# Gated mixing, retention, memory attention and product-key experts for one layer

A Trainium2 kernel in Tile, and a series of changes to it. Each change is traced through the code, then its result is given.

Two Python generators, `main` and `gathers`, emit instructions in turn, chosen by the smaller of two cost clocks. `front` streams weight tiles through the `w` ring, accumulates eight matmuls into an `mm` bank, and hands the bank to post functions that run step by step through `step_all`. Expert rows for the row tiles in `GT` are fetched by indirect DMA into `gbuf`: `u` rows are reduced on VectorE against `x2g`, and `v` rows are combined by TensorE in two `cb` banks. The row tiles in `DT` write their gates to `gsc` through `gs` in the single `big` slot, and `dense` later runs all experts over them with each operand split into two float32r parts. Semaphores come from the tracked accesses, and each tag of a pool has a fixed number of slots that its tiles take at their first write.

## The inputs

The reference program's inputs, by name, type and shape:

~~~text
x_prompt: float32 [1, 1024, 1024]
x_sample: float32 [8, 8, 1024]
mem_prompt: float32 [1, 256, 1024]
cache_mem_k: float32 [1, 8, 256, 4, 256]
cache_mem_v: float32 [1, 8, 256, 4, 256]
state_ret: float32 [1, 8, 4, 128, 128]
w_in: float32 [1, 1024, 3072]
w_s: float32 [1, 4, 128, 128]
b_s: float32 [1, 4, 128]
gate_ln_g: float32 [1, 4, 128]
gate_ln_b: float32 [1, 4, 128]
ret_gn_g: float32 [1, 4, 128]
ret_gn_b: float32 [1, 4, 128]
w_o: float32 [1, 1024, 1024]
ln1_g: float32 [1, 1024]
ln1_b: float32 [1, 1024]
ca_wq: float32 [1, 1024, 1024]
ca_wk: float32 [1, 1024, 1024]
ca_wv: float32 [1, 1024, 1024]
ca_wo: float32 [1, 1024, 1024]
ln2_g: float32 [1, 1024]
ln2_b: float32 [1, 1024]
peer_wq: float32 [1, 1024, 2048]
peer_subkeys: float32 [1, 8, 2, 128, 128]
peer_u: float32 [1, 16384, 1024]
peer_v: float32 [1, 16384, 1024]
ln3_g: float32 [1, 1024]
ln3_b: float32 [1, 1024]
~~~

## The kernel

This version passes the check below.

~~~python
from contextlib import ExitStack
import numpy as np
import concourse.bass as bass
import concourse.tile as tile
from concourse import mybir
from concourse._compat import with_exitstack
F32 = mybir.dt.float32
F32R = mybir.dt.float32r
I32 = mybir.dt.int32
U32 = mybir.dt.uint32
AF = mybir.ActivationFunctionType
ALU = mybir.AluOpType
AX = mybir.AxisListType
D = 1024
NT = 8
SMP = 8
KB = 8
QK = 2
ALPHA = 2.0 ** 0.25
EPS = 1e-5
GAM = [1.0 - 2.0 ** (-5.0 - h) for h in range(4)]
BATCHES = [[0], [1, 2], [3, 8], [4, 5], [6, 7]]
NWB = 5
NG = 6
LAG = 3
NFL = 5
GT = [0, 1, 2, 3, 8]
DT = [4, 5, 6, 7]
FB = 2
COST_G = 2.2
NEG = -3.0e38
def rows(t):
    return 64 if t == SMP else 128
C_OFF = {}
def _consts():
    f = np.float32
    i = np.arange(128, dtype=np.float64)
    cols = []
    off = [0]
    def put(name, a):
        a = np.asarray(a, np.float64).astype(f)
        full = np.zeros((128, int(np.prod(a.shape[1:]))), f)
        full[: a.shape[0]] = a.reshape(a.shape[0], -1)
        C_OFF[name] = (off[0], full.shape[1])
        off[0] += full.shape[1]
        cols.append(full)
    put("ident", np.eye(128))
    inv = (f(1.0) / (f(10000.0) ** (np.arange(64, dtype=f) / f(64)))).astype(f)
    pos = np.zeros((9, 128), f)
    for t in range(8):
        pos[t] = np.arange(128) + 128 * t
    pos[8] = 8192 + np.arange(128) % 8
    ang = (pos[:, :, None] * inv[None, None, :]).astype(f)
    global ROT
    ROT = np.ascontiguousarray(np.stack([np.cos(ang), np.sin(ang)], 2).reshape(9, 128, 128).astype(f))
    g = np.array(GAM)
    s = i[:64] % 8
    bb = i[:64] // 8
    put("qd", np.stack([g[None] ** (i[:, None] + 1), np.pad(g[None] ** (s[:, None] + 1), ((0, 64), (0, 0)))], 1))
    put("kd", np.stack([g[None] ** (127 - i[:, None]), np.pad(g[None] ** (7 - s[:, None]), ((0, 64), (0, 0)))], 1))
    m = (i[None, :] >= i[:, None])[:, None, :] * g[None, :, None] ** (-(i[:, None, None] + 1))
    put("mask", m)
    ms = ((s[None, :] >= s[:, None]) & (bb[None, :] == bb[:, None]))[:, None, :] * g[None, :, None] ** (-(s[:, None, None] + 1))
    put("mask_s", ms)
    put("tri", (i[None, :] >= i[:, None]) * 1.0)
    put("tri_s", ((s[None, :] >= s[:, None]) & (bb[None, :] == bb[:, None])) * 1.0)
    put("bm", (bb[:, None] == np.arange(8)[None]) * 1.0)
    put("iota", np.tile(np.arange(128.0)[None], (128, 1)))
    put("i16", np.tile(np.arange(16.0)[None], (128, 1)))
    return np.concatenate(cols, 1)
CONST = _consts()
class Weights:
    def __init__(self, nc, pool, seq, src):
        self.nc, self.pool, self.seq, self.src = nc, pool, seq, src
        self.tiles = {}
        self.loaded = 0
        self.done = 0
        self.load()
    def load(self):
        while self.loaded < len(self.seq) and self.loaded < self.done + NWB:
            name, c, q = self.seq[self.loaded]
            w = self.pool.tile([128, QK, 512], F32, name="w", tag="w", bufs=NWB)
            self.nc.sync.dma_start(w, self.src[name][c, q])
            self.tiles[self.loaded] = w
            self.loaded += 1
    def mm(self, i, p, lT, last):
        for k in range(KB):
            u = (KB // QK) * i + k // QK
            self.nc.tensor.matmul(p, lhsT=lT(k), rhs=self.tiles[u][:, k % QK, :], start=k == 0, stop=k == KB - 1)
            if last and k % QK == QK - 1:
                del self.tiles[u]
                self.done += 1
                self.load()
@with_exitstack
def body(ctx: ExitStack, tc: tile.TileContext, a):
    nc = tc.nc
    pg = ctx.enter_context(tc.tile_pool(name="pg", bufs=1))
    pc = ctx.enter_context(tc.tile_pool(name="pc", bufs=1, space=bass.MemoryType.PSUM))
    dr = ctx.enter_context(tc.tile_pool(name="dr", bufs=1, space=bass.MemoryType.DRAM))
    ctx.enter_context(tc.manual_schedule())
    fctx = ExitStack()
    sb = fctx.enter_context(tc.tile_pool(name="sb", bufs=1))
    ps = fctx.enter_context(tc.tile_pool(name="ps", bufs=1, space=bass.MemoryType.PSUM))
    def T(shape, tag, bufs=1, dt=F32):
        return sb.tile(shape, dt, name=tag, tag=tag, bufs=bufs)
    def TG(shape, tag, bufs=1, dt=F32):
        return pg.tile(shape, dt, name=tag, tag=tag, bufs=bufs)
    def MM():
        return ps.tile([128, 512], F32, name="mm", tag="mm", bufs=3)
    def SM():
        return ps.tile([128, 512], F32, name="sm", tag="sm", bufs=3)
    def bc(ap1d, n, P=128):
        return bass.AP(tensor=ap1d.tensor, offset=ap1d.offset, ap=[[0, P], [1, n]])
    cst = TG([128, CONST.shape[1]], "cst")
    nc.scalar.dma_start(cst, a["const"])
    def C(name, P=128):
        o, n = C_OFF[name]
        return cst[:P, o:o + n]
    ident = C("ident")
    i16 = C("i16")
    iota = C("iota")
    gsc = dr.tile([16, 128, 128, 32], F32, name="gsc")
    x2Td = {t: dr.tile([128, 8, 128], F32, name=f"x2T{t}") for t in DT}
    qdv = C("qd").rearrange("p (t h) -> p t h", t=2)
    kdv = C("kd").rearrange("p (t h) -> p t h", t=2)
    maskv = C("mask").rearrange("p (h i) -> p h i", h=4)
    maskv_s = C("mask_s").rearrange("p (h i) -> p h i", h=4)
    seq = []
    plan = []
    for bi, batch in enumerate(BATCHES):
        for name, n in (("w_in", 6), ("wk", 2), ("wv", 2), ("w_o", 2), ("wq", 2), ("wo", 2), ("pq", 4)):
            if name in ("wk", "wv") and bi:
                continue
            for c in range(n):
                plan.append((bi, name, c))
                for q in range(KB // QK):
                    seq.append((name, c, q))
    wsT = T([128, 4, 128], "wsT")
    wsS = T([64, 4, 64], "wsS")
    bsT = T([128, 4], "bsT")
    bsS = T([64, 4], "bsS")
    memkT = T([128, 8, 256], "memkT")
    memv = T([128, 2, 1024], "memv")
    S = T([128, 4, 128], "S")
    gl = T([128, 4, 512], "gl")
    diag = None
    mhalf = TG([128, 1], "mhalf")
    nc.vector.memset(mhalf, -0.5)
    def load_small():
        nc.scalar.dma_start(wsT, a["wsT"])
        nc.scalar.dma_start(wsS, a["wsS"])
        nc.scalar.dma_start(bsT, a["bsT"])
        nc.scalar.dma_start(bsS, a["bsS"])
        for j, n in enumerate(("gate_ln_g", "gate_ln_b", "ret_gn_g", "ret_gn_b")):
            nc.scalar.dma_start(gl[:, j, :], bc(a[n], 512))
        nc.vector.tensor_tensor(wsT, wsT, C("tri").unsqueeze(1).to_broadcast([128, 4, 128]), op=ALU.mult)
        nc.vector.tensor_tensor(wsS, wsS, C("tri_s", 64).unsqueeze(1).to_broadcast([64, 4, 64]), op=ALU.mult)
        nc.vector.memset(S, 0.0)
    done = {}
    st = {}
    def stats(src, P, n, tag):
        b = TG([128, 2, 6], "bn_" + tag, 2)
        w = min(n, 512)
        for j in range(n // w):
            nc.vector.bn_stats(b[:P, j, :], src[:, j * w:(j + 1) * w])
        mv = TG([128, 4], "mv_" + tag, 3)
        nc.vector.bn_aggr(mv[:P, 0:2], b[:P, :n // w, :].rearrange("p a b -> p (a b)"))
        nc.vector.tensor_scalar(mv[:P, 2:3], mv[:P, 1:2], EPS, None, op0=ALU.add)
        nc.gpsimd.tensor_tensor(mv[:P, 2:3], mv[:P, 2:3], mhalf[:P], op=ALU.pow)
        nc.vector.scalar_tensor_tensor(mv[:P, 3:4], mv[:P, 0:1], -1.0, mv[:P, 2:3], op0=ALU.mult, op1=ALU.mult)
        return mv
    def norm(out, src, mv, P):
        nc.scalar.activation(out, src, AF.Identity, bias=mv[:P, 3:4], scale=mv[:P, 2:3])
    def transposes(src, P, n):
        p = SM()
        for j in range(n):
            nc.tensor.transpose(p[:, j * P:(j + 1) * P], src[:P, j * 128:(j + 1) * 128], ident[:P, :P])
        return p
    def post_gate(t, c, p):
        P = rows(t)
        uv = T([128, 512], "g1", 3)
        nc.scalar.activation(uv[:P], p[:P], AF.Gelu_apprx_tanh)
        van = uv[:, 256:512]
        for j in range(2):
            g = 2 * c + j
            mv = stats(uv[:P, 256 + j * 128:384 + j * 128], P, 128, "g")
            norm(van[:P, j * 128:(j + 1) * 128], uv[:P, 256 + j * 128:384 + j * 128], mv, P)
        nc.vector.tensor_mul(van[:P], van[:P], gl[:P, 0, c * 256:(c + 1) * 256])
        nc.vector.tensor_add(van[:P], van[:P], gl[:P, 1, c * 256:(c + 1) * 256])
        if t == SMP:
            nc.scalar.dma_start(a["gv_out"][:, c * 256:(c + 1) * 256], van[:64])
        yield
        m = SM()
        w, b = (wsS, bsS) if t == SMP else (wsT, bsT)
        for j in range(2):
            g = 2 * c + j
            nc.tensor.matmul(m[:P, j * 128:(j + 1) * 128], lhsT=w[:, g, :], rhs=van[:P, j * 128:(j + 1) * 128],
                             start=True, stop=True)
        for j in range(2):
            g = 2 * c + j
            nc.vector.scalar_tensor_tensor(st["cat", t][:P, g * 128:(g + 1) * 128], m[:P, j * 128:(j + 1) * 128],
                                           b[:, g:g + 1], uv[:P, j * 128:(j + 1) * 128], op0=ALU.add, op1=ALU.mult)
        yield
    def post_ret(t, h, p):
        P = rows(t)
        smp = t == SMP
        kind = int(smp)
        r = T([128, 5, 128], "ret", 3)
        q, k, v, sg, kd = (r[:P, j, :] for j in range(5))
        nc.scalar.activation(v, p[:P, 256:384], AF.Copy)
        th = T([128, 128], "th", 2)
        nc.scalar.activation(th[:P], p[:P, 384:512], AF.Tanh, scale=0.5)
        co, si = st["rot", t][:P, 0:64], st["rot", t][:P, 64:128]
        tm = T([128, 2, 2, 64], "rt", 1)
        for j, dst, sc in ((0, q, qdv[:P, kind, h:h + 1]), (1, k, 128.0 ** -0.5)):
            x1 = p[:P, j * 128:j * 128 + 64]
            x2 = p[:P, j * 128 + 64:j * 128 + 128]
            stt = nc.vector.scalar_tensor_tensor
            stt(tm[:P, j, 0, :], x2, sc, si, op0=ALU.mult, op1=ALU.mult)
            stt(tm[:P, j, 1, :], x1, sc, si, op0=ALU.mult, op1=ALU.mult)
            stt(dst[:, 0:64], x1, sc, co, op0=ALU.mult, op1=ALU.mult)
            stt(dst[:, 64:128], x2, sc, co, op0=ALU.mult, op1=ALU.mult)
            nc.vector.tensor_sub(dst[:, 0:64], dst[:, 0:64], tm[:P, j, 0, :])
            nc.vector.tensor_add(dst[:, 64:128], dst[:, 64:128], tm[:P, j, 1, :])
        nc.vector.scalar_tensor_tensor(sg, th[:P], 1.0, p[:P, 384:512], op0=ALU.add, op1=ALU.mult)
        nc.scalar.activation(kd, k, AF.Copy, scale=kdv[:P, kind, h:h + 1])
        yield
        tp = SM()
        nc.tensor.transpose(tp[:, 0:P], q, ident[:P, :P])
        nc.tensor.transpose(tp[:, 128:128 + P], k, ident[:P, :P])
        qk = T([128, 2, 128], "g2", 3)
        nc.scalar.activation(qk[:, :, :P], tp[:, :256].rearrange("p (a b) -> p a b", a=2)[:, :, :P], AF.Copy)
        if smp:
            big = T([128, 4096], "big")
            S8, vm, sn = (big[:, j * 1024:(j + 1) * 1024].rearrange("p (b e) -> p b e", b=8) for j in range(3))
            dg = big[:, 3072:3648]
            nc.vector.memset(dg, 0.0)
            nc.sync.dma_start(S8, a["state"].rearrange("(b h) p e -> h p b e", h=4)[h])
            nc.vector.tensor_copy(dg.rearrange("p (b x) -> p b x", x=72)[:, :, 0:8],
                                  tp[:, :64].rearrange("p (b x) -> p b x", x=8))
            nc.vector.tensor_tensor(vm[:64], v.unsqueeze(1).to_broadcast([64, 8, 128]),
                                    C("bm", 64).unsqueeze(2).to_broadcast([64, 8, 128]), op=ALU.mult)
        yield
        ip = SM()
        nc.tensor.matmul(ip[:P, :P], lhsT=qk[:, 1, :P], rhs=qk[:, 0, :P], start=True, stop=True)
        im = T([128, 128], "im", 2)
        nc.vector.tensor_mul(im[:P, :P], ip[:P, :P], (maskv_s if smp else maskv)[:P, h, :])
        yield
        op = SM()
        nc.tensor.matmul(op[:P, :128], lhsT=im[:P, :P], rhs=v, start=True, stop=False)
        if smp:
            for b in range(8):
                nc.tensor.matmul(op[:P, :128], lhsT=dg[:, b * 64:b * 64 + 64], rhs=S8[:, b, :],
                                 start=False, stop=b == 7)
            for j in range(2):
                kv = SM()
                nc.tensor.matmul(kv, lhsT=kd, rhs=vm[:64, 4 * j:4 * j + 4, :].rearrange("p a b -> p (a b)"),
                                 start=True, stop=True)
                nc.vector.scalar_tensor_tensor(sn[:, 4 * j:4 * j + 4, :].rearrange("p a b -> p (a b)"),
                                               S8[:, 4 * j:4 * j + 4, :].rearrange("p a b -> p (a b)"), GAM[h] ** 8, kv,
                                               op0=ALU.mult, op1=ALU.add)
            nc.scalar.dma_start(a["rs_out"].rearrange("(b h) p e -> h p b e", h=4)[h], sn)
        else:
            nc.tensor.matmul(op[:P, :128], lhsT=qk[:, 0, :], rhs=S[:, h, :], start=False, stop=True)
            kv = SM()
            nc.tensor.matmul(kv[:, :128], lhsT=kd, rhs=v, start=True, stop=True)
            nc.vector.scalar_tensor_tensor(S[:, h, :], S[:, h, :], GAM[h] ** 128, kv[:, :128], op0=ALU.mult,
                                           op1=ALU.add)
            if t == NT - 1:
                nc.scalar.dma_start(a["rp_out"][h], S[:, h, :])
        mv = stats(op[:P, :128], P, 128, "r")
        on = T([128, 128], "on", 2)
        norm(on[:P], op[:P, :128], mv, P)
        nc.vector.tensor_mul(on[:P], on[:P], gl[:P, 2, h * 128:(h + 1) * 128])
        nc.vector.tensor_add(on[:P], on[:P], gl[:P, 3, h * 128:(h + 1) * 128])
        nc.vector.scalar_tensor_tensor(st["cat", t][:P, 512 + h * 128:640 + h * 128], sg, 0.5, on[:P], op0=ALU.mult,
                                       op1=ALU.mult)
        yield
    def to_aT(src, t, key):
        P = rows(t)
        aT = T([128, 8, 128], "aT", 3)
        st[key, t] = aT
        for j in range(2):
            p = transposes(src[:, j * 512:(j + 1) * 512], P, 4)
            dst = aT[:, 4 * j:4 * j + 4, :P]
            nc.scalar.activation(dst, p[:, :4 * P].rearrange("p (a b) -> p a b", a=4), AF.Copy)
    def post_cat(t):
        to_aT(st.pop(("cat", t)), t, "catT")
        yield
    def xslice(t):
        return a["xs"] if t == SMP else a["xp"][t * 128:(t + 1) * 128, :]
    def post_res(t, c, p, key, res, which):
        P = rows(t)
        if c == 0:
            if res is None:
                x = T([128, 1024], "nat", 4)
                nc.sync.dma_start(x[:P], xslice(t))
                st["res", t] = x
            else:
                st["res", t] = st.pop((res, t))
            st["pre", t] = T([128, 1024], "nat", 4)
        pre = st["pre", t]
        nc.vector.scalar_tensor_tensor(pre[:P, c * 512:(c + 1) * 512], st["res", t][:P, c * 512:(c + 1) * 512], ALPHA,
                                       p[:P], op0=ALU.mult, op1=ALU.add)
        if c == 0:
            yield
            return
        del st["res", t], st["pre", t]
        mv = stats(pre[:P], P, 1024, "l")
        norm(pre[:P], pre[:P], mv, P)
        g = st["ln", which]
        nc.vector.tensor_mul(pre[:P], pre[:P], g[:P, 0, :])
        nc.vector.tensor_add(pre[:P], pre[:P], g[:P, 1, :])
        if key == "x2":
            x2 = dr.tile([P, 1024], F32, name=f"x2d{t}")
            nc.sync.dma_start(x2, pre[:P])
            done["x2", t] = x2
        else:
            st[key, t] = pre
        yield
        to_aT(pre[:P], t, key + "T")
        if key == "x2" and t in DT:
            nc.sync.dma_start(x2Td[t], st["x2T", t])
        yield
    def load_ln(which):
        g = T([128, 2, 1024], "lng", 1)
        for j, n in enumerate("gb"):
            nc.sync.dma_start(g[:, j, :], bc(a[f"ln{which}_{n}"], 1024))
        st["ln", which] = g
    def softmax(sc, P):
        mx = T([128, 4], "mx", 2)
        nc.vector.tensor_reduce(mx[:P, 0:2], sc[:P].rearrange("p (h m) -> p h m", h=2), axis=AX.X, op=ALU.max,
                                negate=True)
        p = T([128, 512], "g3", 3)
        for j in range(2):
            nc.scalar.activation(p[:P, j * 256:(j + 1) * 256], sc[:P, j * 256:(j + 1) * 256], AF.Exp,
                                 bias=mx[:P, j:j + 1], accum_out=mx[:P, 2 + j:3 + j])
        nc.vector.reciprocal(mx[:P, 2:4], mx[:P, 2:4])
        for j in range(2):
            nc.vector.tensor_scalar(p[:P, j * 256:(j + 1) * 256], p[:P, j * 256:(j + 1) * 256], mx[:P, 2 + j:3 + j], None,
                                    op0=ALU.mult)
        return p
    def post_att(t, c, p):
        P = rows(t)
        qc = T([128, 512], "g1", 3)
        nc.scalar.activation(qc[:P], p[:P], AF.Copy, scale=1.0 / 16.0)
        yield
        tp = transposes(qc[:P], P, 4)
        qT = T([128, 4, 128], "g2", 3)
        nc.scalar.activation(qT, tp.rearrange("p (a b) -> p a b", a=4), AF.Copy)
        yield
        sc = SM()
        for j in range(4):
            nc.tensor.matmul(sc[:, (j // 2) * 256:(j // 2 + 1) * 256], lhsT=qT[:, j, :], rhs=memkT[:, 4 * c + j, :],
                             start=j % 2 == 0, stop=j % 2 == 1)
        pr = softmax(sc, P)
        yield
        tp = transposes(pr[:P], P, 4)
        pT = T([128, 4, 128], "g4", 2)
        nc.scalar.activation(pT, tp.rearrange("p (a b) -> p a b", a=4), AF.Copy)
        if c == 0:
            st["caT", t] = T([128, 8, 128], "aT", 3)
        yield
        cp = SM()
        for d in range(4):
            for mb in range(2):
                nc.tensor.matmul(cp[:, d * 128:(d + 1) * 128],
                                 lhsT=memv[:, mb, c * 512 + d * 128:c * 512 + (d + 1) * 128],
                                 rhs=pT[:, (d // 2) * 2 + mb, :], start=mb == 0, stop=mb == 1)
        nc.scalar.activation(st["caT", t][:, 4 * c:4 * c + 4, :P], cp[:, :4 * P].rearrange("p (a b) -> p a b", a=4),
                             AF.Copy)
        yield
    def post_att_s(c, p):
        t = SMP
        big = T([128, 4096], "big")
        ring = [big[:, j * 512:(j + 1) * 512].rearrange("p (a b) -> p a b", a=2) for j in range(5)]
        dg = big[:, 2560:3712].rearrange("p (d x) -> p d x", d=2)
        nc.vector.memset(dg, 0.0)
        dgv = dg.rearrange("p d (b x) -> p d b x", x=72)[:, :, :, 0:8]
        qc = T([128, 512], "g1", 3)
        nc.scalar.activation(qc[:64], p[:64], AF.Copy, scale=1.0 / 16.0)
        if c == 0:
            st["caT", t] = T([128, 8, 128], "aT", 3)
        tp = transposes(qc[:64], 64, 4)
        qT = T([128, 4, 128], "g2", 3)
        nc.scalar.activation(qT[:, :, :64], tp[:, :256].rearrange("p (a b) -> p a b", a=4), AF.Copy)
        sc = SM()
        for h in range(2):
            nc.vector.tensor_copy(dgv, qT[:, 2 * h:2 * h + 2, :64].rearrange("p d (b x) -> p d b x", x=8))
            for b in range(8):
                kb = ring[(8 * h + b) % 5]
                nc.sync.dma_start(kb, a["ckT"][b, 2 * c + h])
                for j in range(2):
                    nc.tensor.matmul(sc[:64, h * 256:(h + 1) * 256], lhsT=dg[:, j, b * 64:b * 64 + 64], rhs=kb[:, j, :],
                                     start=b == 0 and j == 0, stop=b == 7 and j == 1)
        pr = softmax(sc, 64)
        tp = transposes(pr[:64], 64, 4)
        pT = T([128, 4, 128], "g4", 2)
        nc.scalar.activation(pT[:, :, :64], tp[:, :256].rearrange("p (a b) -> p a b", a=4), AF.Copy)
        cp = SM()
        for h in range(2):
            nc.vector.tensor_copy(dgv, pT[:, 2 * h:2 * h + 2, :64].rearrange("p d (b x) -> p d b x", x=8))
            for b in range(8):
                vb = ring[(16 + 8 * h + b) % 5]
                nc.sync.dma_start(vb, a["cv"][b].rearrange("(mb p) d -> p mb d", p=128)[:, :, c * 512 + h * 256:c * 512 + h * 256 + 256])
                for mb in range(2):
                    nc.tensor.matmul(cp[:64, h * 256:(h + 1) * 256], lhsT=dg[:, mb, b * 64:b * 64 + 64], rhs=vb[:, mb, :],
                                     start=b == 0 and mb == 0, stop=b == 7 and mb == 1)
        ca = T([128, 512], "g1", 3)
        nc.scalar.activation(ca[:64], cp[:64], AF.Copy)
        cp = transposes(ca[:64], 64, 4)
        nc.scalar.activation(st["caT", t][:, 4 * c:4 * c + 4, :64], cp[:, :256].rearrange("p (a b) -> p a b", a=4), AF.Copy)
        yield
    def post_peer(t, c, p, sub):
        P = rows(t)
        dn = t in DT
        if c == 0:
            st["eid", t] = T([128, 2, 128], "eid", 2)
            if dn:
                done["gw", t] = T([128, 128], "gwd", 2)
            else:
                done["gw", t] = TG([128, 128], "gw", NFL)
                done["ix", t] = TG([128, 128], "ix", NFL, I32)
                done["ixT", t] = TG([128, 128], "ixT", NFL, I32)
        q = T([128, 512], "g1", 3)
        nc.scalar.activation(q[:P], p[:P], AF.Copy)
        yield
        tp = transposes(q[:P], P, 4)
        qT = T([128, 4, 128], "g2", 3)
        nc.scalar.activation(qT[:, :, :P], tp[:, :4 * P].rearrange("p (a b) -> p a b", a=4), AF.Copy)
        yield
        sp = SM()
        for j in range(4):
            nc.tensor.matmul(sp[:P, j * 128:(j + 1) * 128], lhsT=qT[:, j, :P], rhs=sub[:, j, :], start=True,
                             stop=True)
        s = T([128, 512], "g3", 3)
        nc.scalar.activation(s[:P], sp[:P], AF.Copy)
        yield
        sv = T([128, 4, 16], "sv", 2)
        si = T([128, 4, 16], "si", 2, U32)
        for j in range(4):
            x = s[:P, j * 128:(j + 1) * 128]
            nc.vector.max(sv[:P, j, 0:8], x)
            nc.vector.max_index(si[:P, j, 0:8], sv[:P, j, 0:8], x)
            nc.vector.match_replace(x, sv[:P, j, 0:8], x, NEG)
            nc.vector.max(sv[:P, j, 8:16], x)
            nc.vector.max_index(si[:P, j, 8:16], sv[:P, j, 8:16], x)
            if j == 1:
                yield
        sif = T([128, 4, 16], "sif", 2)
        nc.vector.tensor_copy(sif[:P], si[:P])
        yield
        cd = T([128, 2, 256], "g4", 2)
        svv = sv[:P].rearrange("p (h c) e -> p h c e", c=2)
        for j in range(2):
            nc.vector.tensor_tensor(cd[:P, j].rearrange("p (x y) -> p x y", x=16),
                                    svv[:, j, 0, :].unsqueeze(2).to_broadcast([P, 16, 16]),
                                    svv[:, j, 1, :].unsqueeze(1).to_broadcast([P, 16, 16]), op=ALU.add)
        fv = T([128, 2, 16], "fv", 2)
        fi = T([128, 2, 16], "fi", 2, U32)
        for j in range(2):
            x = cd[:P, j]
            nc.vector.max(fv[:P, j, 0:8], x)
            nc.vector.max_index(fi[:P, j, 0:8], fv[:P, j, 0:8], x)
            nc.vector.match_replace(x, fv[:P, j, 0:8], x, NEG)
            nc.vector.max(fv[:P, j, 8:16], x)
            nc.vector.max_index(fi[:P, j, 8:16], fv[:P, j, 8:16], x)
        yield
        ab = T([128, 2, 2, 16], "ab", 2, U32)
        nc.vector.tensor_scalar(ab[:P, 0], fi[:P], 4, None, op0=ALU.logical_shift_right)
        nc.vector.tensor_scalar(ab[:P, 1], fi[:P], 15, None, op0=ALU.bitwise_and)
        abf = T([128, 2, 2, 16], "abf", 2)
        nc.vector.tensor_copy(abf[:P], ab[:P])
        ij = T([128, 2, 2, 16], "ij", 2)
        siv = sif[:P].rearrange("p (h c) e -> p c h e", c=2)
        for w in range(2):
            oh = T([128, 2, 16, 16], "oh", 1)
            nc.vector.tensor_tensor(oh[:P].rearrange("p h e x -> p (h e) x"),
                                    abf[:P, w].rearrange("p h e -> p (h e)").unsqueeze(2).to_broadcast([P, 32, 16]),
                                    i16[:P].unsqueeze(1).to_broadcast([P, 32, 16]), op=ALU.is_equal)
            for j in range(2):
                nc.vector.tensor_tensor(oh[:P, j], oh[:P, j], siv[:, w, j, :].unsqueeze(1).to_broadcast([P, 16, 16]),
                                        op=ALU.mult)
            nc.vector.tensor_reduce(ij[:P, w], oh[:P], axis=AX.X, op=ALU.add)
        eid = st["eid", t]
        if dn:
            nc.vector.tensor_copy(eid[:, :, c * 32:(c + 1) * 32].rearrange("p c (h e) -> p c h e", h=2), ij)
        else:
            nc.vector.scalar_tensor_tensor(eid[:P, 0, c * 32:(c + 1) * 32].rearrange("p (h e) -> p h e", h=2), ij[:P, 0],
                                           128.0, ij[:P, 1], op0=ALU.mult, op1=ALU.add)
            nc.vector.tensor_copy(done["ix", t][:P, c * 32:(c + 1) * 32], eid[:P, 0, c * 32:(c + 1) * 32])
        gw = done["gw", t]
        sm = T([128, 4], "smx", 2)
        nc.vector.tensor_scalar(sm[:P, 0:2], fv[:P, :, 0], -1.0, None, op0=ALU.mult)
        for j in range(2):
            nc.scalar.activation(gw[:P, c * 32 + j * 16:c * 32 + j * 16 + 16], fv[:P, j, :], AF.Exp, bias=sm[:P, j:j + 1],
                                 accum_out=sm[:P, 2 + j:3 + j])
        nc.vector.reciprocal(sm[:P, 2:4], sm[:P, 2:4])
        for j in range(2):
            nc.vector.tensor_scalar(gw[:P, c * 32 + j * 16:c * 32 + j * 16 + 16],
                                    gw[:P, c * 32 + j * 16:c * 32 + j * 16 + 16], sm[:P, 2 + j:3 + j], None, op0=ALU.mult)
        done["u", t, c] = True
        yield
        if c == 3 and dn:
            tp = SM()
            for j, src in enumerate((eid[:, 0, :], eid[:, 1, :], gw)):
                nc.tensor.transpose(tp[:, j * 128:(j + 1) * 128], src, ident)
            kt = T([128, 3, 128], "kt", 2)
            nc.scalar.activation(kt, tp[:, :384].rearrange("p (a b) -> p a b", a=3), AF.Copy)
            yield
            n = DT.index(t)
            while st.get("gsl"):
                yield
            st["gsl"] = True
            for q in range(4):
                gs = T([128, 128, 32], "big")
                for tt in range(0, 32, 4):
                    g4 = SM()
                    for r in range(4):
                        tok = q * 32 + tt + r
                        oh = T([128, 2, 128], "ohd", 4)
                        nc.vector.tensor_scalar(oh[:, 0, :], iota, kt[:, 1, tok:tok + 1], None, op0=ALU.is_equal)
                        nc.vector.tensor_scalar(oh[:, 1, :], iota, kt[:, 0, tok:tok + 1], kt[:, 2, tok:tok + 1],
                                                op0=ALU.is_equal, op1=ALU.mult)
                        nc.tensor.matmul(g4[:, r * 128:(r + 1) * 128], lhsT=oh[:, 0, :], rhs=oh[:, 1, :], start=True,
                                         stop=True)
                    nc.scalar.activation(gs[:, :, tt:tt + 4].rearrange("p i t -> p t i"),
                                         g4.rearrange("p (t i) -> p t i", t=4), AF.Copy)
                    if tt % 8 == 4:
                        yield
                nc.sync.dma_start(gsc[4 * n + q], gs)
            st["gsl"] = False
        elif c == 3:
            tp = SM()
            nc.tensor.transpose(tp[:, :P], eid[:P, 0, :], ident[:P, :P])
            nc.vector.tensor_copy(done["ixT", t][:, :P], tp[:, :P])
            done["v", t] = True
        yield
    active = []
    def add(t, g):
        active.append((t, g))
        step_all()
    def step_all():
        for e in list(active):
            try:
                next(e[1])
            except StopIteration:
                active.remove(e)
    def drain(t):
        while any(e[0] == t for e in active):
            step_all()
    def post_mem(which, c, mb, p):
        mk = T([128, 512], "g1", 3)
        nc.scalar.activation(mk, p, AF.Copy)
        nc.scalar.dma_start(a["mk_out" if which == "wk" else "mv_out"][mb * 128:(mb + 1) * 128, c * 512:(c + 1) * 512], mk)
        if which == "wv":
            nc.vector.tensor_copy(memv[:, mb, c * 512:(c + 1) * 512], mk)
            yield
            return
        yield
        tp = transposes(mk, 128, 4)
        nc.vector.tensor_copy(memkT[:, 4 * c:4 * c + 4, mb * 128:(mb + 1) * 128], tp.rearrange("p (a b) -> p a b", a=4))
        yield
    W = Weights(nc, sb, seq, a)
    def front():
        memT = T([128, 2, 8, 128], "big")
        for i, (bi, name, c) in enumerate(plan):
            batch = BATCHES[bi]
            if name == "w_in" and c == 0:
                while fin[0] + NFL < sum(1 for x in GT if x <= batch[-1]):
                    yield None
                for t in batch:
                    P = rows(t)
                    aT = T([128, 8, 128], "aT", 3)
                    nc.sync.dma_start(aT[:, :, :P], a["xsT"] if t == SMP else a["xpT"][t])
                    st["xT", t] = aT
                    st["cat", t] = T([128, 1024], "nat", 4)
                    st["rot", t] = T([128, 128], "rot", 3)
                    nc.scalar.dma_start(st["rot", t], a["rot"][t])
                if bi == 0:
                    load_small()
                    nc.sync.dma_start(memT, a["memT"].rearrange("m p k t -> p m k t"))
            if name == "pq":
                sub = T([128, 4, 128], "sub", 2)
                nc.sync.dma_start(sub, a["subT"][:, 4 * c:4 * c + 4, :])
            if name == "w_o" and c == 0:
                load_ln(1)
            if name == "wo" and c == 0:
                load_ln(2)
            if name in ("wk", "wv"):
                for mb in range(2):
                    p = MM()
                    W.mm(i, p, lambda k: memT[:, mb, k, :], mb == 1)
                    add("m", post_mem(name, c, mb, p))
                    yield 7.5
                continue
            if name == "wq" and c == 0:
                drain("m")
            for t in batch:
                P = rows(t)
                if c == 0:
                    if name == "w_o":
                        drain(t)
                        add(t, post_cat(t))
                    drain(t)
                key = {"w_in": "xT", "w_o": "catT", "wq": "x1T", "wo": "caT", "pq": "x2T"}[name]
                lT = st[key, t]
                p = MM()
                W.mm(i, p[:P], lambda k: lT[:, k, :P], t == batch[-1])
                if c == {"w_in": 5, "w_o": 1, "wq": 1, "wo": 1, "pq": 3}[name]:
                    del st[key, t]
                if name == "w_in":
                    add(t, post_gate(t, c, p) if c < 2 else post_ret(t, c - 2, p))
                elif name == "w_o":
                    add(t, post_res(t, c, p, "x1", None, 1))
                elif name == "wq":
                    add(t, post_att_s(c, p) if t == SMP else post_att(t, c, p))
                elif name == "wo":
                    add(t, post_res(t, c, p, "x2", "x1", 2))
                else:
                    add(t, post_peer(t, c, p, sub))
                yield 9.0
        while active:
            step_all()
            yield 3.0
    fin = [0]
    jobs = []
    for t in GT:
        P = rows(t)
        for k in range(128):
            jobs.append(("u", t, k))
        for r in range(32):
            for c in range(P // 32):
                jobs.append(("v", t, c * 32 + r))
    def finish(y, t, lg, lb):
        P = rows(t)
        mv = stats(y[:P], P, 1024, "y")
        norm(y[:P], y[:P], mv, P)
        nc.vector.tensor_mul(y[:P], y[:P], lg[:P])
        nc.vector.tensor_add(y[:P], y[:P], lb[:P])
        nc.scalar.dma_start(a["ys_out"] if t == SMP else a["yp_out"][t * 128:(t + 1) * 128, :], y[:P])
    def dense():
        ctx2 = ctx.enter_context(ExitStack())
        pd = ctx2.enter_context(tc.tile_pool(name="pd", bufs=1))
        pp = ctx2.enter_context(tc.tile_pool(name="pp", bufs=1, space=bass.MemoryType.PSUM))
        def TD(shape, tag, bufs=1, dt=F32):
            return pd.tile(shape, dt, name=tag, tag=tag, bufs=bufs)
        def split(hi, lo, raw):
            nc.scalar.activation(hi, raw, AF.Copy)
            nc.vector.tensor_tensor(lo, raw, hi.bitcast(F32), op=ALU.subtract)
        nd = len(DT)
        NB = 128
        xh = TD([128, 8, nd * 128], "xh", 1, F32R)
        xl = TD([128, 8, nd * 128], "xl", 1, F32R)
        raw, Uw, Vw, Gb = {}, {}, {}, {}
        NR = 2
        def load_u(i):
            if i < NB:
                raw["u", i] = TD([128, 8, 128], "ur", NR)
                nc.sync.dma_start(raw["u", i], a["Ud"][i])
        def load_v(i):
            if i < NB:
                raw["v", i] = TD([128, 1024], "vr", NR)
                nc.sync.dma_start(raw["v", i], a["V"][i * 128:(i + 1) * 128, :])
        def load_g(q):
            if q < NB // 4:
                Gb[q] = TD([128, 16, 4, 32], "G", 2)
                nc.sync.dma_start(Gb[q].rearrange("p g i t -> p g (i t)"),
                                  gsc[:, :, 4 * q:4 * q + 4, :].rearrange("g p i t -> p g (i t)"))
        def split_u(i):
            if i < NB:
                h, l = TD([128, 8, 128], "uh", 2, F32R), TD([128, 8, 128], "ul", 2, F32R)
                split(h, l, raw.pop(("u", i)))
                Uw[i] = (h, l)
                load_u(i + NR)
        def split_v(i):
            if i < NB:
                h, l = TD([128, 1024], "vh", FB + 1, F32R), TD([128, 1024], "vl", FB + 1, F32R)
                split(h, l, raw.pop(("v", i)))
                Vw[i] = (h, l)
                load_v(i + NR)
        lg, lb = TD([128, 1024], "lg"), TD([128, 1024], "lb")
        nc.sync.dma_start(lg, bc(a["ln3_g"], 1024))
        nc.sync.dma_start(lb, bc(a["ln3_b"], 1024))
        acc = []
        for n, t in enumerate(DT):
            r = TD([128, 1024], "vr", NR)
            r3 = r.rearrange("p (k t) -> p k t", k=8)
            nc.sync.dma_start(r3, x2Td[t])
            split(xh[:, :, n * 128:(n + 1) * 128], xl[:, :, n * 128:(n + 1) * 128], r3)
            y = TD([128, 1024], "acc", nd)
            nc.sync.dma_start(y, done["x2", t])
            acc.append(y)
        for i in range(NR):
            load_u(i)
            load_v(i)
        load_g(0)
        load_g(1)
        split_u(0)
        split_u(1)
        A = {}
        def do_h(i):
            h, l = Uw.pop(i)
            p = pp.tile([128, nd * 128], F32, name="h", tag="h", bufs=2)
            for k in range(8):
                for j, (w, x) in enumerate(((h, xh), (h, xl), (l, xh))):
                    nc.tensor.matmul(p, lhsT=w[:, k, :], rhs=x[:, k, :], start=k == 0 and j == 0, stop=k == 7 and j == 2)
            ga = TD([128, nd * 128], "ga", 2)
            nc.scalar.activation(ga, p, AF.Gelu_apprx_tanh)
            nc.vector.tensor_tensor(ga.rearrange("p (g t) -> p g t", t=32), ga.rearrange("p (g t) -> p g t", t=32),
                                    Gb[i // 4][:, :, i % 4, :], op=ALU.mult)
            ah, al = TD([128, nd * 128], "ah", 2 * FB, F32R), TD([128, nd * 128], "al", 2 * FB, F32R)
            split(ah, al, ga)
            A[i] = (ah, al)
            if i % 4 == 3:
                del Gb[i // 4]
                load_g(i // 4 + 2)
        for i in range(FB):
            do_h(i)
            split_u(i + 2)
            split_v(i)
            yield 5.5
        for f in range(NB // FB):
            for i in range((f + 1) * FB, (f + 2) * FB):
                if i < NB:
                    do_h(i)
                    split_u(i + 2)
                    yield 5.5
            for n, t in enumerate(DT):
                o = [pp.tile([128, 512], F32, name="o", tag="o", bufs=4) for _ in range(2)]
                for b in range(FB):
                    i = f * FB + b
                    for ia, iv in ((0, 0), (0, 1), (1, 0)):
                        for j in range(2):
                            nc.tensor.matmul(o[j], lhsT=A[i][ia][:, n * 128:(n + 1) * 128],
                                             rhs=Vw[i][iv][:, j * 512:(j + 1) * 512],
                                             start=b == 0 and ia + iv == 0, stop=b == FB - 1 and ia == 1)
                for j in range(2):
                    y = acc[n][:, j * 512:(j + 1) * 512]
                    nc.vector.scalar_tensor_tensor(y, y, ALPHA if f == 0 else 1.0, o[j], op0=ALU.mult, op1=ALU.add)
                if f == NB // FB - 1:
                    finish(acc[n], t, lg, lb)
                if n == nd - 1:
                    for b in range(FB):
                        del A[f * FB + b], Vw[f * FB + b]
                        split_v((f + 1) * FB + b)
                yield 2.8
    def main():
        yield from front()
        fctx.close()
        yield from dense()
    def gathers():
        Z = TG([128, 16, 64], "Z")
        nc.vector.memset(Z, 0.0)
        bufs = {}
        x2s = {}
        hd = {}
        comb = {}
        wT = {}
        fl = {}
        def use(m):
            kind, t, i = jobs[m]
            P = rows(t)
            g = bufs.pop(m)
            if kind == "u":
                if i == 0:
                    hd[t] = TG([128, 128], "hd", 1)
                nc.vector.tensor_tensor_reduce(out=g[:P], in0=g[:P], in1=x2s[t][:P], scale=1.0, scalar=0.0, op0=ALU.mult,
                                               op1=ALU.add, accum_out=hd[t][:P, i:i + 1])
                if i == 127:
                    nc.scalar.activation(hd[t][:P], hd[t][:P], AF.Gelu_apprx_tanh)
                    nc.vector.tensor_mul(hd[t][:P], hd[t][:P], done["gw", t][:P])
                    tp = pc.tile([128, 512], F32, name="cb", tag="cb", bufs=2)
                    nc.tensor.transpose(tp[:, :P], hd[t][:P], ident[:P, :P])
                    wT[t] = TG([128, 128], "wT", 1)
                    nc.vector.tensor_copy(wT[t][:, :P], tp[:, :P])
            else:
                c, r = i // 32, i % 32
                if i == 0:
                    comb[t] = [pc.tile([128, 512], F32, name="cb", tag="cb", bufs=2) for _ in range(2)]
                z = (r % 4) * 4
                if c == 0:
                    nc.vector.tensor_copy(Z[:, z:z + P // 32, 31], wT[t][:, :P].rearrange("p (c r) -> p r c", r=32)[:, r, :])
                for n in range(2):
                    nc.tensor.matmul(comb[t][n][32 * c:32 * c + 32, :], lhsT=Z[:, z + c, 31 - r:63 - r], rhs=g[:, n * 512:(n + 1) * 512],
                                     start=r == 0, stop=r == 31, tile_position=(0, 32 * c))
                if i == P - 16:
                    fl[t] = TG([128, 1024], "fy")
                    nc.sync.dma_start(fl[t][:P], done["x2", t])
                if i == P - 1:
                    fin[0] += 1
                    y = fl.pop(t)
                    lg, lb = TG([128, 1024], "gbuf", NG), TG([128, 1024], "gbuf", NG)
                    nc.sync.dma_start(lg, bc(a["ln3_g"], 1024))
                    nc.sync.dma_start(lb, bc(a["ln3_b"], 1024))
                    for n in range(2):
                        nc.vector.scalar_tensor_tensor(y[:P, n * 512:(n + 1) * 512], y[:P, n * 512:(n + 1) * 512], ALPHA,
                                                       comb[t][n][:P], op0=ALU.mult, op1=ALU.add)
                    finish(y, t, lg, lb)
        for m in range(len(jobs) + LAG):
            if m < len(jobs):
                kind, t, i = jobs[m]
                P = rows(t)
                need = ("u", t, i // 32) if kind == "u" else ("v", t)
                while need not in done:
                    yield None
                if kind == "u" and i == 0:
                    x2s[t] = TG([128, 1024], "x2g", 1)
                    nc.sync.dma_start(x2s[t][:P], done["x2", t])
                g = TG([128, 1024], "gbuf", NG)
                bufs[m] = g
                if kind == "u":
                    nc.gpsimd.indirect_dma_start(out=g[:P], out_offset=None, in_=a["U"],
                                                 in_offset=bass.IndirectOffsetOnAxis(ap=done["ix", t][:P, i:i + 1], axis=0))
                else:
                    nc.gpsimd.indirect_dma_start(out=g, out_offset=None, in_=a["V"],
                                                 in_offset=bass.IndirectOffsetOnAxis(ap=done["ixT", t][:, i:i + 1], axis=0))
            if m >= LAG:
                use(m - LAG)
            yield COST_G
    clocks = {"f": 0.0, "g": 0.0}
    gens = {"f": main(), "g": gathers()}
    while gens:
        n = min(gens, key=lambda s: clocks[s])
        try:
            d = next(gens[n])
        except StopIteration:
            del gens[n]
            continue
        if d is None:
            clocks[n] = max([clocks[o] for o in gens if o != n]) + 1e-3
        else:
            clocks[n] += d
def _w(w, n):
    w = w.reshape(KB // QK, QK, 128, n, 512)
    return np.ascontiguousarray(w.transpose(3, 0, 2, 1, 4))
def kernel(**inp):
    import concourse.bacc as _bacc
    import concourse.tile as _tile
    from concourse.bass_utils import run_bass_kernel_spmd as _run
    x = {k: np.asarray(v) for k, v in inp.items()}
    w_in = x["w_in"][0]
    A = np.arange(1024).reshape(2, 4, 128)
    R = np.arange(1024, 3072).reshape(4, 4, 128)
    cols = np.concatenate([np.concatenate([A[0, 2 * c], A[0, 2 * c + 1], A[1, 2 * c], A[1, 2 * c + 1]]) for c in range(2)]
                          + [R[:, h].reshape(-1) for h in range(4)])
    ins = {
        "const": CONST,
        "rot": ROT,
        "xp": x["x_prompt"][0],
        "xs": x["x_sample"].reshape(64, D),
        "xpT": x["x_prompt"][0].reshape(8, 128, 8, 128).transpose(0, 3, 2, 1),
        "xsT": x["x_sample"].reshape(64, 8, 128).transpose(2, 1, 0),
        "memT": x["mem_prompt"][0].reshape(2, 128, 8, 128).transpose(0, 3, 2, 1),
        "ckT": x["cache_mem_k"][0].reshape(8, 256, 4, 2, 128).transpose(0, 2, 4, 3, 1),
        "cv": x["cache_mem_v"][0].reshape(8, 256, D),
        "state": x["state_ret"][0].reshape(32, 128, 128),
        "w_in": _w(w_in[:, cols], 6),
        "wsT": x["w_s"][0].transpose(2, 0, 1),
        "wsS": np.tile(x["w_s"][0][:, :8, :8], (1, 8, 8)).transpose(2, 0, 1),
        "bsT": x["b_s"][0].T,
        "bsS": np.tile(x["b_s"][0][:, :8], (1, 8)).T,
        "subT": x["peer_subkeys"][0].reshape(16, 128, 128).transpose(2, 0, 1),
        "U": x["peer_u"][0],
        "V": x["peer_v"][0],
        "Ud": x["peer_u"][0].reshape(128, 128, 8, 128).transpose(0, 3, 2, 1),
    }
    for n in ("gate_ln_g", "gate_ln_b", "ret_gn_g", "ret_gn_b", "ln1_g", "ln1_b", "ln2_g", "ln2_b", "ln3_g", "ln3_b"):
        ins[n] = x[n].reshape(-1)
    for n, s, k in (("w_o", "w_o", 2), ("wq", "ca_wq", 2), ("wk", "ca_wk", 2), ("wv", "ca_wv", 2), ("wo", "ca_wo", 2),
                    ("pq", "peer_wq", 4)):
        ins[n] = _w(x[s][0], k)
    outs = {"yp_out": (1024, D), "ys_out": (64, D), "mk_out": (256, D), "mv_out": (256, D), "rp_out": (4, 128, 128),
            "rs_out": (32, 128, 128), "gv_out": (64, 512)}
    nc = _bacc.Bacc("TRN2", target_bir_lowering=False, num_devices=1)
    arrays, args = {}, {}
    for n, v in ins.items():
        v = np.ascontiguousarray(v)
        arrays[f"in_{n}_dram"] = v
        args[n] = nc.dram_tensor(f"in_{n}_dram", v.shape, mybir.dt.from_np(v.dtype), kind="ExternalInput").ap()
    for n, s in outs.items():
        args[n] = nc.dram_tensor(f"{n}_dram", s, F32, kind="ExternalOutput").ap()
    with _tile.TileContext(nc) as tc:
        body(tc, args)
    r = _run(nc, [arrays], core_ids=[0]).results[0]
    g = {n: r[f"{n}_dram"] for n in outs}
    return (g["yp_out"].reshape(1, 1024, D), g["ys_out"].reshape(8, 8, D), g["mk_out"].reshape(1, 1, 256, 4, 256),
            g["mv_out"].reshape(1, 1, 256, 4, 256), g["rp_out"].reshape(1, 1, 4, 128, 128),
            g["rs_out"].reshape(1, 8, 4, 128, 128), g["gv_out"].reshape(1, 8, 8, 4, 128))
~~~

## The check

Each version is built for the chip and then run in the instruction-level simulator with its race detector on. The run must end, and the outputs must be finite and agree with the reference within bounds. A version can fail by a data race (a PSUM bank conflict among them), a semaphore race, a deadlock, NaN or inf, wrong values, a read of memory that it has not written, or a refusal by the build. The simulator fills memory that was never written with NaN and refuses most reads of bytes that still belong to an earlier tile. Tile gives a tile its slot at its first write; tiles of one tag take their slots in the order in which the code first writes them, while other ready work may be reordered; a deadlock over slots is found when the kernel is built.

## Change 1, to the kernel above

~~~diff
--- before.py
+++ after.py
@@ -91,6 +91,8 @@
                 del self.tiles[u]
                 self.done += 1
                 self.load()
+            if k % 2:
+                yield 2.2
 @with_exitstack
 def body(ctx: ExitStack, tc: tile.TileContext, a):
     nc = tc.nc
@@ -590,9 +592,9 @@
             if name in ("wk", "wv"):
                 for mb in range(2):
                     p = MM()
-                    W.mm(i, p, lambda k: memT[:, mb, k, :], mb == 1)
+                    yield from W.mm(i, p, lambda k: memT[:, mb, k, :], mb == 1)
                     add("m", post_mem(name, c, mb, p))
-                    yield 7.5
+                    yield 1.0
                 continue
             if name == "wq" and c == 0:
                 drain("m")
@@ -606,7 +608,7 @@
                 key = {"w_in": "xT", "w_o": "catT", "wq": "x1T", "wo": "caT", "pq": "x2T"}[name]
                 lT = st[key, t]
                 p = MM()
-                W.mm(i, p[:P], lambda k: lT[:, k, :P], t == batch[-1])
+                yield from W.mm(i, p[:P], lambda k: lT[:, k, :P], t == batch[-1])
                 if c == {"w_in": 5, "w_o": 1, "wq": 1, "wo": 1, "pq": 3}[name]:
                     del st[key, t]
                 if name == "w_in":
@@ -619,19 +621,20 @@
                     add(t, post_res(t, c, p, "x2", "x1", 2))
                 else:
                     add(t, post_peer(t, c, p, sub))
-                yield 9.0
+                yield 1.5
         while active:
             step_all()
             yield 3.0
     fin = [0]
     jobs = []
-    for t in GT:
-        P = rows(t)
-        for k in range(128):
-            jobs.append(("u", t, k))
-        for r in range(32):
-            for c in range(P // 32):
-                jobs.append(("v", t, c * 32 + r))
+    vj = []
+    for t in GT + [None]:
+        uj = [("u", t, k) for k in range(128)] if t is not None else []
+        n = max(len(uj), len(vj))
+        for i in range(n):
+            for src in (uj, vj):
+                jobs += src[i * len(src) // n:(i + 1) * len(src) // n]
+        vj = [("v", t, c * 32 + r) for r in range(32) for c in range(rows(t) // 32)] if t is not None else []
     def finish(y, t, lg, lb):
         P = rows(t)
         mv = stats(y[:P], P, 1024, "y")
@@ -705,6 +708,8 @@
             for k in range(8):
                 for j, (w, x) in enumerate(((h, xh), (h, xl), (l, xh))):
                     nc.tensor.matmul(p, lhsT=w[:, k, :], rhs=x[:, k, :], start=k == 0 and j == 0, stop=k == 7 and j == 2)
+                if k % 2 and k < 7:
+                    yield 1.35
             ga = TD([128, nd * 128], "ga", 2)
             nc.scalar.activation(ga, p, AF.Gelu_apprx_tanh)
             nc.vector.tensor_tensor(ga.rearrange("p (g t) -> p g t", t=32), ga.rearrange("p (g t) -> p g t", t=32),
@@ -716,16 +721,16 @@
                 del Gb[i // 4]
                 load_g(i // 4 + 2)
         for i in range(FB):
-            do_h(i)
+            yield from do_h(i)
             split_u(i + 2)
             split_v(i)
-            yield 5.5
+            yield 1.35
         for f in range(NB // FB):
             for i in range((f + 1) * FB, (f + 2) * FB):
                 if i < NB:
-                    do_h(i)
+                    yield from do_h(i)
                     split_u(i + 2)
-                    yield 5.5
+                    yield 1.35
             for n, t in enumerate(DT):
                 o = [pp.tile([128, 512], F32, name="o", tag="o", bufs=4) for _ in range(2)]
                 for b in range(FB):
@@ -735,6 +740,8 @@
                             nc.tensor.matmul(o[j], lhsT=A[i][ia][:, n * 128:(n + 1) * 128],
                                              rhs=Vw[i][iv][:, j * 512:(j + 1) * 512],
                                              start=b == 0 and ia + iv == 0, stop=b == FB - 1 and ia == 1)
+                    if b < FB - 1:
+                        yield 1.4
                 for j in range(2):
                     y = acc[n][:, j * 512:(j + 1) * 512]
                     nc.vector.scalar_tensor_tensor(y, y, ALPHA if f == 0 else 1.0, o[j], op0=ALU.mult, op1=ALU.add)
@@ -744,7 +751,7 @@
                     for b in range(FB):
                         del A[f * FB + b], Vw[f * FB + b]
                         split_v((f + 1) * FB + b)
-                yield 2.8
+                yield 1.4
     def main():
         yield from front()
         fctx.close()
@@ -764,19 +771,19 @@
             g = bufs.pop(m)
             if kind == "u":
                 if i == 0:
-                    hd[t] = TG([128, 128], "hd", 1)
+                    hd[t] = TG([128, 128], "hd", 2)
                 nc.vector.tensor_tensor_reduce(out=g[:P], in0=g[:P], in1=x2s[t][:P], scale=1.0, scalar=0.0, op0=ALU.mult,
                                                op1=ALU.add, accum_out=hd[t][:P, i:i + 1])
                 if i == 127:
                     nc.scalar.activation(hd[t][:P], hd[t][:P], AF.Gelu_apprx_tanh)
                     nc.vector.tensor_mul(hd[t][:P], hd[t][:P], done["gw", t][:P])
+            else:
+                c, r = i // 32, i % 32
+                if i == 0:
                     tp = pc.tile([128, 512], F32, name="cb", tag="cb", bufs=2)
                     nc.tensor.transpose(tp[:, :P], hd[t][:P], ident[:P, :P])
                     wT[t] = TG([128, 128], "wT", 1)
                     nc.vector.tensor_copy(wT[t][:, :P], tp[:, :P])
-            else:
-                c, r = i // 32, i % 32
-                if i == 0:
                     comb[t] = [pc.tile([128, 512], F32, name="cb", tag="cb", bufs=2) for _ in range(2)]
                 z = (r % 4) * 4
                 if c == 0:
~~~

The change makes `W.mm` and `do_h` generators that yield between matmuls, and interleaves each tile's `v` jobs with the next tile's `u` jobs. Two things are to be checked: whether every call of `W.mm` and `do_h` runs to its end before its result is read, and whether `hd`, `x2g`, `wT` and `cb` have slots enough for two overlapping tiles.

`W.mm` has two call sites and `do_h` has two, and all four now read `yield from`. Each `add(...)` follows its call, so the eight matmuls are emitted before a post function reads `p`, and `A[i]` is set after the last inner yield. `front` stays suspended meanwhile, so the `lT`, `P` and `mb` in the lambdas do not change. The matmuls that `gathers` inserts write `cb` tiles, each a whole 2 KiB bank, so their `start` flags clear nothing of the open group.

At a boundary the jobs run u(t,127), the last v(t-1), u(t+1,0), v(t,0). `hd[t+1]` is first written before the transpose of `hd[t]`: two are live, in two slots. The next `x2g` load waits for the reduce of u(t,127), which is emitted after the load; its gather is already issued and it reads only the old tile.

The old `wT` is last read by the `Z` copy at `r` 31, earlier. `comb[t-1]` is read out two uses before the new `tp`. `tp` and `comb[t][0]` take those two slots, and `comb[t][1]` takes that of `tp` after the `wT` copy.

Verdict: it passes the check.

Result: the version passed the check.

## Change 2, on top of change 1

~~~diff
--- before.py
+++ after.py
@@ -576,12 +576,19 @@
                     aT = T([128, 8, 128], "aT", 3)
                     nc.sync.dma_start(aT[:, :, :P], a["xsT"] if t == SMP else a["xpT"][t])
                     st["xT", t] = aT
-                    st["cat", t] = T([128, 1024], "nat", 4)
+                    st["cat", t] = T([128, 1024], "nat", 3)
                     st["rot", t] = T([128, 128], "rot", 3)
                     nc.scalar.dma_start(st["rot", t], a["rot"][t])
                 if bi == 0:
                     load_small()
                     nc.sync.dma_start(memT, a["memT"].rearrange("m p k t -> p m k t"))
+            if name == "w_in":
+                gl = T([128, 2, 256], "gl", 3)
+                for j, n in enumerate("gb"):
+                    if c < 2:
+                        nc.sync.dma_start(gl[:, j, :], bc(a["gate_ln_" + n][c * 256:(c + 1) * 256], 256))
+                    else:
+                        nc.sync.dma_start(gl[:, j, :128], bc(a["ret_gn_" + n][(c - 2) * 128:(c - 1) * 128], 128))
             if name == "pq":
                 sub = T([128, 4, 128], "sub", 2)
                 nc.sync.dma_start(sub, a["subT"][:, 4 * c:4 * c + 4, :])
~~~

The change requests the `cat` tiles with three `nat` buffers and makes `front` load a per-chunk `gl` tile under the existing tag. Two things are to be checked: whether tag `gl`, requested with two shapes and two buffer counts, gets slots without waiting on the `gl` that `post_gate` and `post_ret` read, and whether `nat`, requested with 3 and 4 buffers, holds every live `cat`, `res` and `pre` tile.

`body` first asks for `gl` with `T([128, 4, 512], "gl")`, and `T` has `bufs=1` as its default. `T` hands `tag=tag, bufs=bufs` to pool `sb`. The new line `gl = T([128, 2, 256], "gl", 3)` asks the same pool for the same tag with three. Two shapes are no obstacle, since a tag's slots are sized to its largest tile, but a tag owns one number of slots, and 1 and 3 contradict each other.

The first entry of `plan` is `w_in` with `c` 0, so `front` reaches this request in its first pass, before any matmul is emitted or any slot is waited for. The assignment also makes `gl` local to `front`, so `post_gate` and `post_ret` would go on reading the tile of `body`.

`nat` carries the same fault. Its first request, for `cat` a few lines above, says 3 and meets no earlier count. The request for 4 comes in `post_res`, which first runs at `w_o`, after all `w_in` chunks. The `gl` request is met first, and the build stops there.

Verdict: the build refuses it.

Result: the version was refused by the build.

~~~text
AssertionError: In a pool, same tags must have the same bufs, align_bytes and offset, but bufs 3 != 1 or align_bytes 32 != 32 or offset None != None for gl
  line 840, in body: d = next(gens[n])
  line 763, in main: yield from front()
  line 586, in front: gl = T([128, 2, 256], "gl", 3)
  line 107, in T: return sb.tile(shape, dt, name=tag, tag=tag, bufs=bufs)
~~~

## Change 3, to the kernel above

~~~diff
--- before.py
+++ after.py
@@ -15,14 +15,14 @@
 NT = 8
 SMP = 8
 KB = 8
-QK = 2
+QK = 1
 ALPHA = 2.0 ** 0.25
 EPS = 1e-5
 GAM = [1.0 - 2.0 ** (-5.0 - h) for h in range(4)]
 BATCHES = [[0], [1, 2], [3, 8], [4, 5], [6, 7]]
-NWB = 5
-NG = 6
-LAG = 3
+NWB = 8
+NG = 10
+LAG = 7
 NFL = 5
 GT = [0, 1, 2, 3, 8]
 DT = [4, 5, 6, 7]
@@ -91,6 +91,8 @@
                 del self.tiles[u]
                 self.done += 1
                 self.load()
+            if k % 2:
+                yield 2.2
 @with_exitstack
 def body(ctx: ExitStack, tc: tile.TileContext, a):
     nc = tc.nc
~~~

The change halves the weight tile to one k-block, raises NWB, NG and LAG, and adds a yield inside `W.mm`. Two things are to be checked: whether both call sites of `W.mm` issue its matmuls into `p` before the post functions read it, and whether ten `gbuf` slots fit in SBUF and cover a LAG of seven plus `lg` and `lb`.

With a `yield` in its body, `W.mm` is a generator function. Both call sites keep the plain statement `W.mm(i, p, ...)`, which creates a generator and drops it. No weight matmul is emitted, and the post functions read a `p` that nothing wrote. That is a fault of the emitted program, which counts only once the program is scheduled; the pools have to be placed before that.

A LAG of seven keeps eight gathers live, and with `lg` and `lb` that is exactly ten. The bytes decide. Ten 4 KiB slots are 40 KiB. With `cst` of 1256 columns (4.9), `gw`, `ix` and `ixT` (7.5), `x2g`, `Z` and `fy` (12), `hd` and `wT` (1) and 0.9 of statistics, `pg` holds 66.3 KiB. The Trainium skill's SBUF page gives 208 KiB usable per partition, which leaves 141.7.

In `sb`, `w` takes 8 × 2 = 16 KiB. `nat` and `big` (32), `aT` (12), `memkT`, `memv`, `gl` and `lng` (32), `g1` to `g3` (18), `ret` (7.5) and 34.2 of smaller tags bring it to 151.7. `sb` overruns by ten KiB, and the build refuses it.

Verdict: the build refuses it.

Result: the version was refused by the build.

~~~text
ValueError: Not enough space for pool "sb" with 151.6875 kb per partition, max_allocated=0 in MemoryType.SB. There was 141.53125 kb per partition left
  Pool allocated at kernel.py:104
  line 886, in kernel: body(tc, args)
~~~

## Change 4, on top of change 1

~~~diff
--- before.py
+++ after.py
@@ -307,7 +307,7 @@
         if c == 0:
             yield
             return
-        del st["res", t], st["pre", t]
+        del st["pre", t]
         mv = stats(pre[:P], P, 1024, "l")
         norm(pre[:P], pre[:P], mv, P)
         g = st["ln", which]
@@ -520,7 +520,7 @@
                     g4 = SM()
                     for r in range(4):
                         tok = q * 32 + tt + r
-                        oh = T([128, 2, 128], "ohd", 4)
+                        oh = T([128, 2, 128], "ohd", 2)
                         nc.vector.tensor_scalar(oh[:, 0, :], iota, kt[:, 1, tok:tok + 1], None, op0=ALU.is_equal)
                         nc.vector.tensor_scalar(oh[:, 1, :], iota, kt[:, 0, tok:tok + 1], kt[:, 2, tok:tok + 1],
                                                 op0=ALU.is_equal, op1=ALU.mult)
~~~

The change keeps `st["res", t]` in the dictionary after the second half of `post_res` and cuts `ohd` from four buffers to two. Two things are to be checked: whether the `nat` slot behind `st["res", t]` is released in time for the later `nat` tiles, and whether two `ohd` slots let the one-hot writes and the matmuls that read them advance in order.

The last instruction on a `res` tile is the `scalar_tensor_tensor` of the second half, emitted above the changed line. A slot is released when all accessors of its tile have finished, and a dictionary entry is no accessor. `st["res", t]` is read only in `post_res`, and the next call with `c == 0` overwrites it before reading. So the live `nat` tiles stay as they were: in a batch of two, `cat` of the second with `x` and `pre` of the first, then `x` and `pre` of both, and later two `x1` with two `pre`. The peak is four, for four slots.

For each token VectorE writes both halves of `oh`, and one matmul reads both. With two slots, the first write for token k + 2 waits for the matmul of token k, which needs only its own `oh` and the `sm` slot of `g4`. Every `sm` tile is read in the same step that requests it, so the readers of older ones are already emitted. The copy into `gs` waits at most for the last accesses of the previous `big` tile, also emitted, and `gsl` admits one builder. No matmul waits for a later `oh`.

Verdict: it passes the check.

Result: the version passed the check.

## Change 5, to the kernel above

~~~diff
--- before.py
+++ after.py
@@ -509,9 +509,6 @@
             nc.scalar.activation(kt, tp[:, :384].rearrange("p (a b) -> p a b", a=3), AF.Copy)
             yield
             n = DT.index(t)
-            while st.get("gsl"):
-                yield
-            st["gsl"] = True
             for q in range(4):
                 gs = T([128, 128, 32], "big")
                 for tt in range(0, 32, 4):
@@ -526,10 +523,8 @@
                                          stop=True)
                     nc.scalar.activation(gs[:, :, tt:tt + 4].rearrange("p i t -> p t i"),
                                          g4.rearrange("p (t i) -> p t i", t=4), AF.Copy)
-                    if tt % 8 == 4:
-                        yield
+                    yield
                 nc.sync.dma_start(gsc[4 * n + q], gs)
-            st["gsl"] = False
         elif c == 3:
             tp = SM()
             nc.tensor.transpose(tp[:, :P], eid[:P, 0, :], ident[:P, :P])
~~~

The change removes the `gsl` flag that let one tile at a time build its `gs` blocks, and yields after every four tokens. Two things are to be checked: whether the one `big` slot passes from one `gs` to the next only after the store to `gsc`, and whether `sm` and `ohd` slots held by a waiting tile leave the other able to reach that store.

`big` has one slot, and a `gs` gives it up only after `nc.sync.dma_start(gsc[4 * n + q], gs)`, which follows eight groups of four tokens. Each group now ends in a `yield`. Tile 5 entered `active` one `add` after tile 4, so when tile 4 emits its second group, tile 5 emits its first. The copy of that group's `g4` writes tile 5's own `gs` and waits for `big`, which tile 4 holds with six groups to go.

`sm` has three slots, and tile 5's `g4` keeps one. The same `step_all` then steps the `post_ret` generators of tiles 6 and 7. The Trainium skill's PSUM page states that ScalarE and VectorE queues are strict FIFO. `norm(on[:P], op[:P, :128], mv, P)` stands behind the blocked copy, so `op` keeps the second slot. The multiply on `on` waits for that norm, and the `im` product stands behind it on VectorE, so `ip` keeps the third.

The next `tp`, and after it tile 4's third `g4`, get no `sm` slot. Tile 4's store waits for that group, `big` for the store, tile 5's copy for `big`, and `sm` for the copy. The circle is closed.

Verdict: it deadlocks.

Result: the version deadlocked.

~~~text
DeadlockException: Deadlock detected!
Tile w_9948 (needed by I-9949, InstDMACopy from kernel.py::83) is waiting for a slot of tag 'w' (without tag= or offset=, a tile's tag is its name) of pool 'sb' (bufs=5); all of that tag's slots are held by w_9529, w_9706, w_9710, w_9714, w_9718.
Tile big_9738 (needed by I-9756, InstActivation from kernel.py::524) is waiting for a slot of tag 'big' (without tag= or offset=, a tile's tag is its name) of pool 'sb' (bufs=1); all of that tag's slots are held by big_9625.
Tile sm_9779 (needed by I-9780, InstMatmult from kernel.py::229) is waiting for a slot of tag 'sm' (without tag= or offset=, a tile's tag is its name) of pool 'ps' (bufs=3); all of that tag's slots are held by sm_9739, sm_9757, sm_9775.
[cut]
~~~

## Change 6, to the kernel above

~~~diff
--- before.py
+++ after.py
@@ -20,9 +20,9 @@
 EPS = 1e-5
 GAM = [1.0 - 2.0 ** (-5.0 - h) for h in range(4)]
 BATCHES = [[0], [1, 2], [3, 8], [4, 5], [6, 7]]
-NWB = 5
+NWB = 6
 NG = 6
-LAG = 3
+LAG = 4
 NFL = 5
 GT = [0, 1, 2, 3, 8]
 DT = [4, 5, 6, 7]
~~~

The change raises the weight ring NWB from five to six and the gather lag LAG from three to four, with NG left at six. Two things are to be checked: whether six `gbuf` slots serve the gathers in flight together with `lg` and `lb` at a tile's end without a circular wait, and whether the sixth `w` buffer fits in SBUF beside the other front tiles.

With LAG four, each pass gathers job m and then emits `use(m - 4)`, so five gathers are live. At a row tile's last `v` job, that job and four later gathers hold five slots and `lg` takes the sixth. `lb` takes the slot of the last `v` job, whose matmuls are emitted just above. The following gather waits for `lg` or `lb`. `finish` is already emitted by then and needs no later gather, so the `gbuf` waits form no circle.

A `w` tile `[128, QK, 512]` is 4 KiB, so the ring grows to 24 KiB. The other `sb` tags take 135.7: `nat` and `big` 32, `memkT`, `memv`, `gl` and `lng` 32, `g1` to `g3` 18, `aT` 12, `ret` 7.5, and 34.2 in smaller ones. The sum is 159.7 KiB.

`pg` stays open beside it with 50.3: `gbuf` 24, `x2g`, `Z` and `fy` 12, the `gw`, `ix` and `ixT` rings 7.5, `cst` 4.9, `hd` and `wT` 1, statistics 0.9. The Trainium skill's SBUF page gives 208 KiB usable per partition, so 157.7 remain. `sb` is two KiB too large, and the build refuses it.

Verdict: the build refuses it.

Result: the version was refused by the build.

~~~text
ValueError: Not enough space for pool "sb" with 159.6875 kb per partition, max_allocated=0 in MemoryType.SB. There was 157.53125 kb per partition left
  Pool allocated at kernel.py:102
  line 884, in kernel: body(tc, args)
~~~

## Change 7, on top of change 1

~~~diff
--- before.py
+++ after.py
@@ -746,6 +746,10 @@
                     y = acc[n][:, j * 512:(j + 1) * 512]
                     nc.vector.scalar_tensor_tensor(y, y, ALPHA if f == 0 else 1.0, o[j], op0=ALU.mult, op1=ALU.add)
                 if f == NB // FB - 1:
+                    if n == 0:
+                        lg, lb = TD([128, 1024], "vr", NR), TD([128, 1024], "vr", NR)
+                        nc.sync.dma_start(lg, bc(a["ln3_g"], 1024))
+                        nc.sync.dma_start(lb, bc(a["ln3_b"], 1024))
                     finish(acc[n], t, lg, lb)
                 if n == nd - 1:
                     for b in range(FB):
@@ -757,7 +761,7 @@
         fctx.close()
         yield from dense()
     def gathers():
-        Z = TG([128, 16, 64], "Z")
+        Z = TG([128, 8, 64], "Z")
         nc.vector.memset(Z, 0.0)
         bufs = {}
         x2s = {}
@@ -785,7 +789,7 @@
                     wT[t] = TG([128, 128], "wT", 1)
                     nc.vector.tensor_copy(wT[t][:, :P], tp[:, :P])
                     comb[t] = [pc.tile([128, 512], F32, name="cb", tag="cb", bufs=2) for _ in range(2)]
-                z = (r % 4) * 4
+                z = (r % 2) * 4
                 if c == 0:
                     nc.vector.tensor_copy(Z[:, z:z + P // 32, 31], wT[t][:, :P].rearrange("p (c r) -> p r c", r=32)[:, r, :])
                 for n in range(2):
~~~

The change reloads `lg` and `lb` into the two `vr` buffers for the last dense round and halves `Z` to two groups of four columns. Two things are to be checked: whether both `vr` slots are free of raw V blocks when `lg` and `lb` are written, and whether each `Z` group is rewritten only after the matmuls of two rows before have read it.

With `NB` 128 and `FB` 2 the last round is `f` 63, and it uses V blocks 126 and 127. Both were split at the end of round 62, where `split_v((f + 1) * FB + b)` popped their raw tiles. The `load_v(i + NR)` inside asks for blocks 128 and 129 and emits nothing. So the two `vr` slots have as last accessors the split instructions of 126 and 127, all emitted before the new loads, and no V load follows. The request says `NR` like every other `vr` request. `lg` and `lb` are rebound at `n == 0`, before the first `finish`, and keep their values for the other three row tiles.

`Z` now has groups 0 to 3 and 4 to 7, and `z + c` is at most 7. The jobs run `r` outside `c`, so all matmuls of row r, at 128 rows eight from four blocks by two halves, are emitted before the copy for row r + 2 at `c == 0` writes the same group. That copy waits for those reads and they wait for nothing later. It rewrites only column 31, so the zeros of the memset remain around it in every window `31 - r:63 - r`.

Verdict: it passes the check.

Result: the version passed the check.
